# A change to a kernel

A Trainium2 kernel in Tile. Each change is traced through the code before it is run; then its result is given, and at the end why.

## The inputs

From the reference program:

~~~python
D_MODEL = 1024
BATCH = 1
SEQ = 128
DEPTH = 2
DEC_BATCH = 1
DEC_SEQ = 256
PAST_LEN = 128
GRID_W = 64
MIX_WIDTH = D_MODEL
A_WIDTH = MIX_WIDTH // 2
A_HEADS = 4
A_V_DIM = A_WIDTH // A_HEADS
A_QK_DIM = A_V_DIM // 2
B_WIDTH = MIX_WIDTH // 4
C_WIDTH = MIX_WIDTH - A_WIDTH - B_WIDTH
C_GROUPS = 4
C_GROUP_DIM = C_WIDTH // C_GROUPS
CHUNK = 128
CONV_W = 3
D_FF = 4 * D_MODEL
Q_BLOCK = 128
ROPE_BASE = 10000.0
ROPE_AXIS_DIM = A_QK_DIM // 2
IN_WIDTH = 3 * A_WIDTH + 3 * B_WIDTH + 2 * C_WIDTH
EPS = 1e-6
kernel_name = 'hybrid_diffattn_conv_chunkmlp_prefix_dit'
_drawn_inputs = setup_inputs
def setup_inputs(seed: int = 0) -> dict:
    key = jax.random.key(seed)
    ks = jax.random.split(key, 24)
    n = lambda k, s, sc: jax.random.normal(k, s, jnp.float32) * sc
    return {
        'x_prompt': n(ks[0], (BATCH, SEQ, D_MODEL), 1.0),
        'x_sample': n(ks[1], (DEC_BATCH, DEC_SEQ, D_MODEL), 1.0),
        'cache_k': n(ks[2], (DEC_BATCH, DEPTH, PAST_LEN, A_HEADS, 2 * A_QK_DIM), 1.0),
        'cache_v': n(ks[3], (DEC_BATCH, DEPTH, PAST_LEN, A_HEADS, A_V_DIM), 1.0),
        'c': n(ks[4], (DEC_BATCH, D_MODEL), 1.0),
        'c_ctx': n(ks[5], (D_MODEL,), 1.0),
        'w_mod': n(ks[6], (DEPTH, D_MODEL, 6 * D_MODEL), 0.5 * D_MODEL ** -0.5),
        'b_mod': n(ks[7], (DEPTH, 6 * D_MODEL), 0.02),
        'norm_mix': 1.0 + n(ks[8], (DEPTH, D_MODEL), 0.02),
        'norm_mlp': 1.0 + n(ks[9], (DEPTH, D_MODEL), 0.02),
        'w_in': n(ks[10], (DEPTH, D_MODEL, IN_WIDTH), D_MODEL ** -0.5),
        'lam_q1': n(ks[11], (DEPTH, A_QK_DIM), 0.1),
        'lam_k1': n(ks[12], (DEPTH, A_QK_DIM), 0.1),
        'lam_q2': n(ks[13], (DEPTH, A_QK_DIM), 0.1),
        'lam_k2': n(ks[14], (DEPTH, A_QK_DIM), 0.1),
        'subln': 1.0 + n(ks[15], (DEPTH, A_V_DIM), 0.02),
        'conv_w': n(ks[16], (DEPTH, CONV_W, B_WIDTH), CONV_W ** -0.5),
        'conv_b': n(ks[17], (DEPTH, B_WIDTH), 0.02),
        'w_s': n(ks[18], (DEPTH, C_GROUPS, CHUNK, CHUNK), CHUNK ** -0.5),
        'b_s': 1.0 + n(ks[19], (DEPTH, C_GROUPS, CHUNK), 0.02),
        'w_out': n(ks[20], (DEPTH, MIX_WIDTH, D_MODEL), MIX_WIDTH ** -0.5),
        'w_up': n(ks[21], (DEPTH, D_MODEL, D_FF), D_MODEL ** -0.5),
        'w_down': n(ks[22], (DEPTH, D_FF, D_MODEL), D_FF ** -0.5),
        'norm_final': 1.0 + n(ks[23], (D_MODEL,), 0.02),
    }
def setup_inputs(seed=0):
    import zlib
    import numpy as np
    out = dict(_drawn_inputs(seed))
    spreads = {}
    factors = {'norm_mix': 2.843,
     'norm_mlp': 4.576,
     'lam_q1': 6.32,
     'lam_k1': 6.1,
     'lam_q2': 7.442,
     'lam_k2': 8.0,
     'subln': 64.0,
     'conv_b': 24.869,
     'b_s': 25.344,
     'norm_final': 8.447,
     'cache_k': 8.0,
     'cache_v': 8.0}
    for name, (base, spread) in spreads.items():
        noise = np.random.default_rng([zlib.crc32(name.encode()), seed]).standard_normal(out[name].shape)
        drawn = base * np.exp(spread * noise) if base else spread * noise
        out[name] = __import__('jax').numpy.asarray(drawn.astype(out[name].dtype))
    for name, factor in factors.items():
        out[name] = (out[name] * factor).astype(out[name].dtype)
    return out
~~~

## The kernel

This version passes the check below.

~~~python
import heapq
import math
from contextlib import ExitStack
import concourse.bass as bass
import concourse.tile as tile
from concourse import mybir
from concourse._compat import with_exitstack
F32 = mybir.dt.float32
F32R = mybir.dt.float32r
AF = mybir.ActivationFunctionType
ALU = mybir.AluOpType
AX = mybir.AxisListType
P = 128
DM = 1024
KT = DM // P
DEPTH = 2
TP = 128
TS = 256
T = TP + TS
NH = 4
GRID_W = 64
EPS = 1e-6
FT = 4 * DM // P
HALF = FT // 2
GROUPS = ((0, 0, TP), (1, TP, T))
S_BMOD, S_NMIX, S_NMLP, S_SUBLN, S_CW, S_CB = 0, 48, 56, 64, 65, 71
S_LAYER = 73
S_FINAL = DEPTH * S_LAYER
S_ALL = S_FINAL + KT
Q0, K0, V0, GB0, GC0, XI0, U0, VS0 = 0, 512, 1024, 1536, 1792, 2048, 2304, 2560
TE = T + 2
@with_exitstack
def dit_kernel(ctx, tc, xT, cT, wmod, wmodT, wall, ck, cv, ws, lam, bs_in, small, rope, ident_in, yT, kT_out, v_out):
    nc = tc.nc
    const = ctx.enter_context(tc.tile_pool(name="const", bufs=1))
    wpool = ctx.enter_context(tc.tile_pool(name="wpool", bufs=1))
    work = ctx.enter_context(tc.tile_pool(name="work", bufs=2))
    ps = ctx.enter_context(tc.tile_pool(name="ps", bufs=1, space=bass.MemoryType.PSUM))
    ctx.enter_context(tc.manual_schedule(engines={mybir.EngineType.PE}))
    mm = nc.tensor.matmul
    c_sb = const.tile([P, KT, 2], F32, name="c_sb")
    nc.sync.dma_start(c_sb, cT)
    ident = const.tile([P, P], F32, name="ident")
    nc.scalar.dma_start(ident, ident_in)
    x = const.tile([P, KT, T], F32, name="x")
    sm = const.tile([P, S_ALL], F32, name="sm")
    nc.scalar.dma_start(sm, small)
    bs = const.tile([P, DEPTH, 2, P], F32, name="bs")
    rp = const.tile([P, 2, TS], F32, name="rp")
    ones_d = const.tile([P, P], F32, name="ones_d")
    nc.vector.memset(ones_d, 1.0 / DM)
    eps_t = const.tile([P, 1], F32, name="eps_t")
    nc.vector.memset(eps_t, EPS)
    nc.scalar.preload_act_table_set("natural_log_exp_and_others")
    sct = const.tile([P, KT, 32], F32, name="sct")
    nc.vector.memset(sct, 0.0)
    se = const.tile([P, KT, 2], F32, name="se")
    nc.scalar.activation(se, c_sb, AF.Exp, scale=-1.0)
    nc.vector.tensor_scalar_add(se, se, 1.0)
    nc.vector.reciprocal(se, se)
    nc.vector.tensor_mul(sct[:, :, 0:2], c_sb, se)
    state = {"chunk": 0}
    def raw_chunk(src):
        r = wpool.tile([P, 1024], F32, tag="raw", name="raw", bufs=6)
        nc.sync.dma_start(r, src)
        return r
    def chunk(r=None):
        i = state["chunk"]
        state["chunk"] = i + 1
        if r is None:
            r = raw_chunk(wall[i])
        else:
            nc.sync.dma_start(r, wall[i])
        hi = wpool.tile([P, 1024], F32R, tag="whi", name="whi", bufs=4)
        nc.scalar.copy(hi, r)
        lo = wpool.tile([P, 1024], F32R, tag="wlo", name="wlo", bufs=4)
        nc.vector.tensor_sub(lo, r, hi.bitcast(F32))
        return hi, lo
    queue = []
    clock = [0, 0]
    def start(gen, delay):
        clock[1] += 1
        heapq.heappush(queue, (clock[0] + delay, clock[1], gen))
    def step():
        _, _, gen = heapq.heappop(queue)
        wait = next(gen, None)
        if wait is not None:
            start(gen, wait)
    def tick(n=1):
        for _ in range(n):
            clock[0] += 1
            while queue and queue[0][0] <= clock[0]:
                step()
    def drain():
        while queue:
            clock[0] = max(clock[0], queue[0][0])
            step()
    def acc_tile(name="acc"):
        return ps.tile([P, 512], F32, tag="acc", name=name, bufs=4)
    def misc_tile(name="misc"):
        return ps.tile([P, 512], F32, tag="misc", name=name, bufs=3)
    def mm3(out, w, a, wsl, asl, first, last):
        (wh, wl), (ah, al) = w, a
        mm(out, wh[wsl], ah[asl], start=first, stop=False)
        mm(out, wh[wsl], al[asl], start=False, stop=False)
        mm(out, wl[wsl], ah[asl], start=False, stop=last)
    modv = [const.tile([P, 6, KT, 2], F32, name=f"modv{d}") for d in range(DEPTH)]
    amix = [const.tile([P, KT, 2], F32, name=f"amix{d}") for d in range(DEPTH)]
    amlp = [const.tile([P, KT, 2], F32, name=f"amlp{d}") for d in range(DEPTH)]
    def mod_done(d, v, base):
        o = d * S_LAYER + S_BMOD + v * KT
        nc.vector.tensor_add(modv[d][:, v], base, sm[:, o : o + KT].unsqueeze(2).to_broadcast([P, KT, 2]))
        if v in (1, 4):
            o = d * S_LAYER + (S_NMIX if v == 1 else S_NMLP)
            nc.vector.scalar_tensor_tensor(
                (amix if v == 1 else amlp)[d],
                modv[d][:, v],
                1.0,
                sm[:, o : o + KT].unsqueeze(2).to_broadcast([P, KT, 2]),
                ALU.add,
                ALU.mult,
            )
    wait = [2]
    def mod_products():
        for i, (d, v) in enumerate(MOD_PE):
            pm = ps.tile([P, 256], F32, tag="mod", name="pm", bufs=1)
            for kt in range(KT):
                w = raw_chunk(wmod[i, kt])
                for j in range(4):
                    mm(
                        pm[32 * j : 32 * j + 32, :],
                        sct[:, kt, :],
                        w[:, 256 * j : 256 * j + 256],
                        start=(kt == 0),
                        stop=(kt == KT - 1),
                    )
                if kt < KT - 1:
                    yield wait[0]
            tr = work.tile([P, KT, 32], F32, name="tr", tag="rtmp", bufs=1)
            nc.vector.transpose(tr.rearrange("p a b -> p (a b)"), pm)
            mod_done(d, v, tr[:, :, 0:2])
            if i < len(MOD_PE) - 1:
                yield wait[0]
    cb = const.tile([P, 2, DM], F32, name="cb")
    def spread_silu():
        for g in range(2):
            for half in range(2):
                dg = work.tile([P, 4, P], F32, name="dg", tag="e")
                for i in range(4):
                    nc.vector.tensor_scalar_mul(dg[:, i], ident, sct[:, 4 * half + i, g : g + 1])
                pb = acc_tile("pb")
                mm(pb, ones_d, dg.rearrange("p a b -> p (a b)"), start=True, stop=True)
                nc.scalar.mul(cb[:, g, 512 * half : 512 * half + 512], pb, float(DM))
    def mod_sums():
        for i, (d, v) in enumerate(MOD_DVE):
            mr = work.tile([P, KT, 2], F32, name="mr", bufs=2)
            for dt in range(KT):
                w = raw_chunk(wmodT[i, dt])
                for g in range(2):
                    junk = work.tile([P, DM], mybir.dt.bfloat16, name="junk", tag="rope", bufs=1)
                    nc.vector.scalar_tensor_tensor(
                        junk, w, 1.0, cb[:, g], ALU.mult, ALU.mult, accum_out=mr[:, dt, g : g + 1]
                    )
                if dt < KT - 1:
                    yield
            mod_done(d, v, mr)
            yield
    products = mod_products()
    sums = mod_sums()
    def until(steps, n):
        for i in range(n):
            r = next(steps)
            if i < n - 1:
                yield r
    def advance(steps, n=1):
        for _ in range(n):
            next(steps, None)
    stat = {}
    def stat_tile(dt, end=False):
        sq = work.tile([P, T], F32, name="sq", tag="tA", bufs=4)
        nc.scalar.activation(sq, x[:, dt, :], AF.Square)
        if dt == 0:
            stat["sq0"] = sq
        elif dt == 1:
            stat["acc"] = work.tile([P, T], F32, name="sacc", bufs=1)
            nc.vector.scalar_tensor_tensor(stat["acc"], stat["sq0"], 8.0 * EPS, sq, ALU.add, ALU.add)
        elif dt < KT - 1:
            nc.gpsimd.tensor_add(stat["acc"], stat["acc"], sq)
        elif end:
            stat["last"] = sq
        else:
            nc.vector.tensor_add(stat["acc"], stat["acc"], sq)
    def rsqrt_refined(y, a, ms):
        nc.vector.tensor_mul(a, y, y)
        nc.vector.scalar_tensor_tensor(a, a, -0.5, ms, ALU.mult, ALU.mult)
        nc.vector.scalar_tensor_tensor(y, a, 1.5, y, ALU.add, ALU.mult)
    def rstd_of_x(end=False):
        pm = misc_tile("pstat")
        mm(pm[:, 0:T], ones_d, stat["acc"], start=True, stop=not end)
        if end:
            mm(pm[:, 0:T], ones_d, stat["last"], start=False, stop=True)
        y = work.tile([P, T], F32, name="rstd", bufs=1)
        a = work.tile([P, T], F32, name="rtmp", tag="rtmp", bufs=1)
        nc.scalar.activation(y, pm[:, 0:T], AF.Ln)
        nc.scalar.activation(y, y, AF.Exp, scale=-0.5)
        rsqrt_refined(y, a, pm[:, 0:T])
        return y
    hh = const.tile([P, KT, TE], F32R, name="hh")
    hl = const.tile([P, KT, TE], F32R, name="hl")
    def normed(dt, rstd, scale, shift):
        t = work.tile([P, T], F32, name="t", tag="tA", bufs=4)
        for g, a, b in GROUPS:
            nc.vector.scalar_tensor_tensor(
                t[:, a:b], x[:, dt, a:b], scale[:, dt, g : g + 1], rstd[:, a:b], ALU.mult, ALU.mult
            )
        for g, a, b in GROUPS:
            nc.scalar.activation(hh[:, dt, a:b], t[:, a:b], AF.Identity, bias=shift[:, dt, g : g + 1])
        for g, a, b in GROUPS:
            nc.vector.scalar_tensor_tensor(
                hl[:, dt, a:b], t[:, a:b], shift[:, dt, g : g + 1], hh[:, dt, a:b].bitcast(F32),
                ALU.add, ALU.subtract,
            )
    def scaled(dt, scale):
        for g, a, b in GROUPS:
            nc.scalar.activation(hh[:, dt, a:b], x[:, dt, a:b], AF.Identity, scale=scale[:, dt, g : g + 1])
        for g, a, b in GROUPS:
            nc.vector.scalar_tensor_tensor(
                hl[:, dt, a:b], x[:, dt, a:b], scale[:, dt, g : g + 1], hh[:, dt, a:b].bitcast(F32),
                ALU.mult, ALU.subtract,
            )
    def shift_columns(shift):
        nc.scalar.copy(hh[:, :, T:TE], shift)
        nc.vector.tensor_sub(hl[:, :, T:TE], shift, hh[:, :, T:TE].bitcast(F32))
    def residual(dt, pacc, gate):
        for g, a, b in GROUPS:
            nc.vector.scalar_tensor_tensor(
                x[:, dt, a:b], pacc[:, a:b], gate[:, dt, g : g + 1], x[:, dt, a:b], ALU.mult, ALU.add
            )
    def proj_tiles(a, n=1, cols=T, name="acc", w=None):
        w = w or [chunk() for _ in range(n)]
        pt = [acc_tile(name) for _ in range(n)]
        for kt in range(KT):
            for i in range(n):
                mm3(pt[i][:, 0:cols], w[i], a, (slice(None), slice(kt * P, kt * P + P)),
                    (slice(None), kt, slice(0, cols)), kt == 0, kt == KT - 1)
                tick()
        return pt
    def proj_tokens(a, width, ws=()):
        out = [acc_tile("nat") for _ in range(T // P)]
        per = 1024 // width
        for c in range(KT // per):
            wh, wl = ws[c] if c < len(ws) else chunk()
            for i in range(per):
                kt = c * per + i
                cols = slice(i * width, i * width + width)
                for tt in range(T // P):
                    ah = a[0][:, kt, tt * P : tt * P + P]
                    al = a[1][:, kt, tt * P : tt * P + P]
                    o = out[tt][:, 0:width]
                    mm(o, ah, wh[:, cols], start=(kt == 0), stop=False)
                    mm(o, ah, wl[:, cols], start=False, stop=False)
                    mm(o, al, wh[:, cols], start=False, stop=(kt == KT - 1))
                    if width == 512 or tt < 2:
                        tick(1 if tt < 2 else 2)
        return out
    zp = [const.tile([P, T + 3], F32, name=f"zp{i}") for i in range(2)]
    for z in zp:
        nc.gpsimd.memset(z, 0.0)
    ZSEG = ((0, TP, 1), (TP, T, 2))
    KSEG = ((0, 0, TP, 0), (1, TP, T, 2 * TP))
    neg_lam = const.tile([P, DEPTH], F32, name="neg_lam")
    subg = const.tile([P, DEPTH], F32, name="subg")
    def lambdas(d):
        li = 0.8 - 0.6 * math.exp(-0.3 * d)
        lv = work.tile([P, 4, 64], F32, name="lv", tag="e")
        nc.sync.dma_start(lv, lam[d])
        pr = work.tile([P, 2, 64], F32, name="lpr", bufs=1)
        nc.vector.tensor_mul(pr, lv[:, 0::2, :], lv[:, 1::2, :])
        s2 = work.tile([P, 2], F32, name="ls", bufs=1)
        nc.vector.reduce_sum(s2, pr, axis=AX.X)
        nc.scalar.activation(s2, s2, AF.Exp)
        nc.vector.tensor_sub(neg_lam[:, d : d + 1], s2[:, 1:2], s2[:, 0:1])
        nc.vector.tensor_scalar_add(neg_lam[:, d : d + 1], neg_lam[:, d : d + 1], -li)
        s = d * S_LAYER + S_SUBLN
        nc.vector.tensor_scalar_mul(subg[:, d : d + 1], sm[:, s : s + 1], 1.0 - li)
    def shift_products(raws, shift, bias):
        sh = const.tile([P, KT, 32], F32, name="sh")
        nc.vector.memset(sh, 0.0)
        nc.vector.tensor_copy(sh[:, :, 0:2], shift)
        sel = const.tile([P, 2], F32, name="sel")
        nc.vector.reduce_sum(sel, ident.rearrange("p (j g) -> p g j", j=4)[:, 0:2], axis=AX.X)
        pb = misc_tile("psh")
        for r in range(2):
            for j in range(4):
                kt = 4 * r + j
                mm(pb[32 * j : 32 * j + 32, :], sh[:, kt, :], raws[:, :, kt * P : kt * P + P], start=(r == 0), stop=(r == 1))
        sb = work.tile([P, 512], F32, name="shb", tag="e")
        nc.scalar.copy(sb, pb)
        yield 3
        po = misc_tile("psb")
        for i in range(4):
            mm(po[:, 2 * i : 2 * i + 2], sb[:, i * P : i * P + P], sel, start=True, stop=True)
        nc.vector.tensor_copy(bias, po[:, 0:8].rearrange("p (i g) -> p i g", g=2))
    for d in range(DEPTH):
        lay = d * S_LAYER
        a = (hh, hl)
        if d == 0:
            raws = wpool.tile([P, 4, 1024], F32, tag="hidH", name="raws")
            advance(products, 4)
            spread_silu()
            advance(products, 4)
            w = [chunk(raws[:, i]) for i in range(2)]
            for dt in range(KT):
                nc.sync.dma_start(x[:, dt], xT[:, dt])
            for dt in range(KT):
                scaled(dt, amix[d])
            w2 = [chunk(raws[:, i]) for i in range(2, 4)]
            for dt in range(KT):
                stat_tile(dt)
            start(until(products, KT), 14)
            pre = proj_tiles(a, 2, T, "pkq", w)
            rstd = rstd_of_x()
            pre += proj_tiles(a, 2, T, "pkq", w2)
            drain()
        else:
            pre = proj_tiles(a, 2, TE, "pkq")
            rstd = rstd_of_x()
            pre += proj_tiles(a, 2, TE, "pkq")
        y = wpool.tile([P, 2, KT, T], F32R, tag="hidH", name="y") if d > 0 else None
        mix = wpool.tile([P, HALF * T], F32, tag="hidL", name="mix")
        q_t = mix[:, 0:768].rearrange("p (h t) -> p h t", h=2)
        k_t = mix[:, 768:1792].rearrange("p (h t) -> p h t", h=2)
        v_t = mix[:, 1792:3328].rearrange("p (n c) -> p n c", n=3)
        cv_t = mix[:, 3328:3840]
        wsT = mix[:, 3840:4352].rearrange("p (g t) -> p g t", g=NH)
        vsn = mix[:, 4352:5120].rearrange("p (n c) -> p n c", n=3)
        def split_y(i, yf):
            nc.scalar.copy(y[:, 0, i], yf)
            nc.vector.tensor_sub(y[:, 1, i], yf, y[:, 0, i].bitcast(F32))
        def rope_apply(t):
            rt = work.tile([P, 2, TS], F32, name="rt", tag="rope", bufs=1)
            sh, t1 = rt[:, 0], rt[:, 1]
            nc.vector.stream_shuffle(sh, t, [(i + 16) % 32 for i in range(32)])
            nc.gpsimd.tensor_mul(sh, sh, rp[:, 1])
            nc.gpsimd.tensor_mul(t1, t, rp[:, 0])
            nc.gpsimd.tensor_add(t, t1, sh)
        parts = {}
        def finish_qk(h):
            q, k = q_t[:, h % 2], k_t[:, h % 2]
            nc.sync.dma_start(k[:, TP : 2 * TP], ck[d, h])
            nc.sync.dma_start(kT_out[d, h], k[:, 0:TP])
            rope_apply(k[:, 2 * TP :])
            rope_apply(q[:, TP:T])
            qs = work.tile([P, 2, TS], F32R, name="qs")
            kh = work.tile([P, 2, T], F32R, name="kh")
            kl = work.tile([P, T], F32R, name="kl")
            lo, hi = slice(0, 64), slice(64, 128)
            for c, (own, other) in enumerate(((lo, hi), (hi, lo))):
                nc.scalar.copy(qs[own, c], q[own, TP:T])
                nc.scalar.copy(kh[own, c], k[own, TP:])
                nc.scalar.copy(kh[other, c], k[own, TP:])
                nc.vector.tensor_sub(qs[other, c], q[own, TP:T], qs[own, c].bitcast(F32))
                nc.vector.tensor_sub(kl[own], k[own, TP:], kh[own, c].bitcast(F32))
            parts[h] = qs, kh, kl
        def qk_evict(h, pk, pq, rstd):
            for g, s0, s1, off in KSEG:
                nc.vector.tensor_mul(k_t[:, h % 2, off : off + s1 - s0], pk[:, s0:s1], rstd[:, s0:s1])
            nc.vector.scalar_tensor_tensor(q_t[:, h % 2], pq[:, 0:T], 0.125, rstd, ALU.mult, ALU.mult)
        def qk_shift(h, bias):
            for g, s0, s1, off in KSEG:
                kk = k_t[:, h % 2, off : off + s1 - s0]
                nc.scalar.activation(kk, kk, AF.Identity, bias=bias[:, 2 * h, g : g + 1])
                qq = q_t[:, h % 2, s0:s1]
                nc.scalar.activation(qq, qq, AF.Identity, bias=bias[:, 2 * h + 1, g : g + 1])
        def qk_proj(h):
            (pk,) = proj_tiles(a, name="pk")
            for g, s0, s1, off in KSEG:
                nc.scalar.copy(k_t[:, h % 2, off : off + s1 - s0], pk[:, s0:s1])
            (pq,) = proj_tiles(a, name="pq")
            nc.scalar.mul(q_t[:, h % 2], pq[:, 0:T], 0.125)
            finish_qk(h)
        def attend_unit(h, u):
            nk = TP if u == 0 else T
            nm = work.tile([P, 2], F32, name="nm")
            e = work.tile([P, 2, T], F32, name="e", tag="e")
            s = work.tile([P, 2], F32, name="s")
            qs, kh, kl = parts[h]
            for c in range(2):
                sc = misc_tile("sc")
                r = slice(64 * c, 64 * c + 64)
                if u == 0:
                    mm(sc[:, 0:TP], q_t[r, h % 2, 0:TP], k_t[r, h % 2, 0:TP], start=True, stop=True)
                else:
                    cols = slice((u - 1) * P, u * P)
                    mm(sc[:, 0:T], qs[:, c, cols], kh[:, c], start=True, stop=False)
                    mm(sc[:, 0:T], qs[r, c, cols], kl[r], start=False, stop=True)
                nc.vector.tensor_reduce(nm[:, c : c + 1], sc[:, 0:nk], AX.X, ALU.max, negate=True)
                nc.scalar.activation(
                    e[:, c, 0:nk], sc[:, 0:nk], AF.Exp, bias=nm[:, c : c + 1], accum_out=s[:, c : c + 1]
                )
            nc.vector.reciprocal(s, s)
            nc.vector.tensor_scalar_mul(s[:, 1:2], s[:, 1:2], neg_lam[:, d : d + 1])
            nc.vector.tensor_scalar_mul(e[:, 1, 0:nk], e[:, 1, 0:nk], s[:, 1:2])
            nc.vector.scalar_tensor_tensor(e[:, 0, 0:nk], e[:, 0, 0:nk], s[:, 0:1], e[:, 1, 0:nk], ALU.mult, ALU.add)
            return e
        at_tiles = {}
        def transpose_unit(h, u, e):
            nk = TP if u == 0 else T
            pt = misc_tile("pt")
            for j in range(nk // P):
                nc.tensor.transpose(pt[:, j * P : j * P + P], e[:, 0, j * P : j * P + P], ident)
            if u == 0:
                at_tiles[h] = (
                    work.tile([P, P], F32, name="atp"),
                    work.tile([P, 3, TS], F32, name="ats"),
                )
                nc.scalar.copy(at_tiles[h][0], pt[:, 0:P])
            else:
                nc.scalar.copy(
                    at_tiles[h][1][:, :, (u - 1) * P : u * P], pt[:, 0:T].rearrange("p (j q) -> p j q", j=3)
                )
        def attend_out(h):
            atp, ats = at_tiles[h]
            cols = slice(h * P, h * P + P)
            po = misc_tile("po")
            mm(po[:, 0:TP], v_t[:, 0, cols], atp, start=True, stop=True)
            for j, vv in enumerate((cv_t[:, cols], v_t[:, 1, cols], v_t[:, 2, cols])):
                mm(po[:, TP:T], vv, ats[:, j, :], start=(j == 0), stop=(j == 2))
            sq = work.tile([P, T], F32, name="osq", bufs=1)
            nc.scalar.activation(sq, po[:, 0:T], AF.Square)
            return po, sq
        def attend_norm(h, po, sq):
            pm = misc_tile("pms")
            mm(pm[:, 0:T], ones_d, sq, start=True, stop=True)
            ms = work.tile([P, T], F32, name="oms", bufs=1)
            nc.scalar.activation(ms, pm[:, 0:T], AF.Identity, bias=eps_t, scale=float(DM // P))
            r = work.tile([P, T], F32, name="orr", bufs=1)
            nc.scalar.activation(r, ms, AF.Ln)
            nc.scalar.activation(r, r, AF.Exp, scale=-0.5)
            rsqrt_refined(r, sq, ms)
            yf = work.tile([P, T], F32, name="yf", tag="tA", bufs=4)
            nc.vector.scalar_tensor_tensor(yf, po[:, 0:T], subg[:, d : d + 1], r, ALU.mult, ALU.mult)
            split_y(h, yf)
        def attention(h, u):
            e = attend_unit(h, u)
            yield 12
            transpose_unit(h, u, e)
            if u == 2:
                yield 6
                po, sq = attend_out(h)
                yield 4
                attend_norm(h, po, sq)
        def conv(ct):
            (pg,) = proj_tiles(a, name="pgc")
            gc = work.tile([P, T], F32, name="gc", tag="tB", bufs=2)
            nc.scalar.copy(gc, pg[:, 0:T])
            (px,) = proj_tiles(a, name="pxi")
            z = zp[ct]
            for s0, s1, off in ZSEG:
                nc.vector.tensor_mul(z[:, s0 + off : s1 + off], px[:, s0:s1], gc[:, s0:s1])
            w = lambda i: sm[:, lay + S_CW + 2 * i + ct : lay + S_CW + 2 * i + ct + 1]
            b = sm[:, lay + S_CB + ct : lay + S_CB + ct + 1]
            cz = work.tile([P, T + 1], F32, name="cz", tag="tB", bufs=2)
            nc.gpsimd.tensor_scalar(cz, z[:, 0 : T + 1], w(0), b, ALU.mult, ALU.add)
            nc.vector.scalar_tensor_tensor(cz, z[:, 1 : T + 2], w(1), cz, ALU.mult, ALU.add)
            nc.vector.scalar_tensor_tensor(cz, z[:, 2 : T + 3], w(2), cz, ALU.mult, ALU.add)
            (pb,) = proj_tiles(a, name="pgb")
            yf = work.tile([P, T], F32, name="yf", tag="tA", bufs=4)
            for s0, s1, off in ZSEG:
                nc.vector.tensor_mul(yf[:, s0:s1], pb[:, s0:s1], cz[:, s0 + off - 1 : s1 + off - 1])
            split_y(NH + ct, yf)
        def chunk_mlp_tokens():
            nat = proj_tokens(a, 256)
            for i, pt in enumerate(nat):
                nc.scalar.copy(vsn[:, i, :], pt[:, 0:256])
        def chunk_mlp(ct):
            (pu,) = proj_tiles(a, name="pu")
            pm = misc_tile("pmix")
            for g2 in range(2):
                g = 2 * ct + g2
                for i in range(3):
                    mm(pm[64 * g2 : 64 * g2 + 64, i * P : i * P + P], vsn[:, i, 64 * g : 64 * g + 64], wsT[:, g, :],
                       start=True, stop=True)
            mx = work.tile([P, 3, P], F32, name="mx", tag="tB", bufs=2)
            nc.vector.tensor_add(
                mx, pm[:, 0:T].rearrange("p (a b) -> p a b", a=3),
                bs[:, d, ct].unsqueeze(1).to_broadcast([P, 3, P]),
            )
            yf = work.tile([P, T], F32, name="yf", tag="tA", bufs=4)
            nc.vector.tensor_mul(yf, pu[:, 0:T], mx.rearrange("p a b -> p (a b)"))
            split_y(NH + 2 + ct, yf)
        bias = work.tile([P, 4, 2], F32, name="bias", bufs=1)
        if d > 0:
            for i in range(4):
                nc.vector.tensor_copy(bias[:, i], pre[i][:, T:TE])
        for h in range(2):
            qk_evict(h, pre[2 * h], pre[2 * h + 1], rstd)
        vw = [chunk() for _ in range(2)]
        for dt in range(KT):
            normed(dt, rstd, amix[d], modv[d][:, 0])
        if d == 0:
            nc.sync.dma_start(rp, rope)
            nc.sync.dma_start(bs, bs_in)
        nc.sync.dma_start(cv_t, cv[d])
        nc.sync.dma_start(wsT, ws[d])
        def first_heads():
            if d == 0:
                yield from shift_products(raws, modv[0][:, 0], bias)
            nc.vector.tensor_scalar_mul(bias[:, 1::2], bias[:, 1::2], 0.125)
            for h in range(2):
                qk_shift(h, bias)
                finish_qk(h)
            if d == 0:
                for i in range(DEPTH):
                    lambdas(i)
        start(first_heads(), 1)
        for h in range(NH):
            for u in range(3):
                start(attention(h, u), 20 + 8 * (3 * h + u) + (4 if h > 1 else 0))
        if d == 0:
            wait[0] = 5
            start(products, 2)
        nat = proj_tokens(a, 512, vw)
        for i, pt in enumerate(nat):
            nc.scalar.copy(v_t[:, i, :], pt)
        nc.sync.dma_start(v_out[d], v_t[:, 0, :])
        if d == 0:
            y = wpool.tile([P, 2, KT, T], F32R, tag="hidH", name="y")
        for h in range(2, NH):
            qk_proj(h)
        for ct in range(2):
            conv(ct)
        chunk_mlp_tokens()
        for ct in range(2):
            chunk_mlp(ct)
        drain()
        shift_columns(modv[d][:, 3])
        def finish_mixer(dt, pt):
            residual(dt, pt, modv[d][:, 2])
            scaled(dt, amlp[d])
            stat_tile(dt)
        order = (4, 5, 6, 7, 0, 1, 2, 3)
        for i0 in range(0, KT, 2):
            wts = [chunk() for _ in range(2)]
            outs = [acc_tile("po2") for _ in range(2)]
            for n, kt in enumerate(order):
                for i in range(2):
                    mm3(outs[i][:, 0:T], wts[i], (y[:, 0], y[:, 1]), (slice(None), slice(kt * P, kt * P + P)),
                        (slice(None), kt, slice(None)), n == 0, n == KT - 1)
            for i in range(2):
                finish_mixer(i0 + i, outs[i])
        rstd = None
        for f in range(2):
            ah = wpool.tile([P, HALF, T], F32R, tag="hidH", name="ah")
            al = wpool.tile([P, HALF, T], F32R, tag="hidL", name="al")
            for i0 in range(0, HALF, 2):
                n = 2 if i0 == 0 and f == 0 else 1
                for i1 in range(i0, i0 + 2, n):
                    pts = proj_tiles(a, n, TE, "pup")
                    if rstd is None:
                        rstd = rstd_of_x()
                    for i, pt in enumerate(pts, i1):
                        r = work.tile([P, T], F32, name="relu", tag="tA", bufs=4)
                        ub = work.tile([P, 2], F32, name="ub")
                        nc.vector.tensor_copy(ub, pt[:, T:TE])
                        nc.vector.tensor_mul(r, pt[:, 0:T], rstd)
                        for g, s0, s1 in GROUPS:
                            nc.scalar.activation(r[:, s0:s1], r[:, s0:s1], AF.Relu, bias=ub[:, g : g + 1])
                        nc.scalar.activation(r, r, AF.Square)
                        nc.scalar.copy(ah[:, i], r)
                        nc.vector.tensor_sub(al[:, i], r, ah[:, i].bitcast(F32))
                if i0 % 4 >= UP_SKIP[2 * d + f]:
                    advance(sums)
            if f == 1 and d + 1 < DEPTH:
                shift_columns(modv[d + 1][:, 0])
            for dt in range(KT):
                pt = acc_tile("pdn")
                for c in range(2):
                    w = chunk()
                    for k in range(8):
                        kt = c * 8 + k
                        mm3(pt[:, 0:T], w, (ah, al), (slice(None), slice(k * P, k * P + P)),
                            (slice(None), kt, slice(None)), kt == 0, kt == HALF - 1)
                    if d == 0:
                        advance(sums)
                residual(dt, pt, modv[d][:, 5])
                if f == 1:
                    last = d + 1 == DEPTH
                    if not last:
                        scaled(dt, amix[d + 1])
                    stat_tile(dt, last)
                    if last:
                        g = sm[:, S_FINAL + dt : S_FINAL + dt + 1]
                        nc.scalar.activation(x[:, dt], x[:, dt], AF.Identity, scale=g)
    rstd = rstd_of_x(True)
    for dt in range(KT):
        eng = nc.gpsimd if dt in (2, 5, 7) else nc.vector
        eng.tensor_mul(x[:, dt], x[:, dt], rstd)
        nc.sync.dma_start(yT[dt], x[:, dt])
UP_SKIP = (0, 0, 0, 0)
MOD_PE = ((0, 1), (0, 0), (0, 2), (0, 3), (0, 4))
MOD_DVE = ((0, 5), (1, 1), (1, 0), (1, 2), (1, 3), (1, 4), (1, 5))
_OUTS = [((KT, P, T), "float32"), ((DEPTH, NH, P, TP), "float32"), ((DEPTH, TP, 512), "float32")]
def _tiles(w, cols):
    import numpy as np
    return np.ascontiguousarray(w[:, cols : cols + P].reshape(KT, P, P).transpose(1, 0, 2)).reshape(P, 1024)
def _pack(inp):
    import numpy as np
    A = {k: np.asarray(v) for k, v in inp.items()}
    xt = np.concatenate([A["x_prompt"][0], A["x_sample"][0]], 0).T
    out = {"xT": xt.reshape(KT, P, T).transpose(1, 0, 2)}
    out["cT"] = np.stack([A["c_ctx"], A["c"][0]], 1).reshape(KT, P, 2).transpose(1, 0, 2)
    wm = A["w_mod"].reshape(DEPTH, KT, P, 6, KT, 4, 32)
    out["wmod"] = np.stack([wm[d, :, :, v].transpose(0, 1, 3, 2, 4) for d, v in MOD_PE]).reshape(-1, KT, P, 1024)
    wm = A["w_mod"].reshape(DEPTH, DM, 6, KT, P)
    out["wmodT"] = np.stack([wm[d, :, v].transpose(1, 2, 0) for d, v in MOD_DVE])
    chunks = []
    for d in range(DEPTH):
        w = A["w_in"][d]
        kq = [_tiles(w, base + h * P) for h in range(NH) for base in (K0, Q0)]
        wv = w[:, V0 : V0 + 512].reshape(4, 2, P, 512).transpose(0, 2, 1, 3)
        ahead = 4
        chunks += kq[:ahead] + list(wv.reshape(4, P, 1024)) + kq[ahead:]
        for ct in range(2):
            for base in (GC0, XI0, GB0):
                chunks.append(_tiles(w, base + ct * P))
        wv = w[:, VS0 : VS0 + 256].reshape(2, 4, P, 256).transpose(0, 2, 1, 3)
        chunks += list(wv.reshape(2, P, 1024))
        for ct in range(2):
            chunks.append(_tiles(w, U0 + ct * P))
        for i in range(KT):
            chunks.append(_tiles(A["w_out"][d], i * P))
        for f in range(2):
            for i in range(HALF):
                chunks.append(_tiles(A["w_up"][d], (f * HALF + i) * P))
            for dt in range(KT):
                for c in range(2):
                    r0 = f * 2048 + c * 1024
                    chunks.append(_tiles(A["w_down"][d][r0 : r0 + 1024], dt * P))
    out["wall"] = np.stack(chunks)
    out["ck"] = A["cache_k"][0].transpose(0, 2, 3, 1)
    out["cv"] = A["cache_v"][0].reshape(DEPTH, P, 512)
    out["ws"] = A["w_s"].transpose(0, 3, 1, 2)
    small = np.zeros((P, S_ALL), np.float32)
    lam = np.stack([A[n] for n in ("lam_q1", "lam_k1", "lam_q2", "lam_k2")], 1)
    out["lam"] = np.broadcast_to(lam[:, None], (DEPTH, P, 4, 64))
    out["bs"] = np.repeat(A["b_s"].reshape(DEPTH, 2, 2, P), 64, 2).transpose(2, 0, 1, 3)
    col = lambda v: v.reshape(-1, P).T
    for d in range(DEPTH):
        o = d * S_LAYER
        small[:, o + S_BMOD : o + S_BMOD + 48] = col(A["b_mod"][d])
        small[:, o + S_NMIX : o + S_NMIX + 8] = col(A["norm_mix"][d])
        small[:, o + S_NMLP : o + S_NMLP + 8] = col(A["norm_mlp"][d])
        small[:, o + S_SUBLN] = A["subln"][d]
        small[:, o + S_CW : o + S_CW + 6] = col(A["conv_w"][d])
        small[:, o + S_CB : o + S_CB + 2] = col(A["conv_b"][d])
    small[:, S_FINAL:] = col(A["norm_final"])
    out["small"] = small
    inv = (10000.0 ** (-np.arange(0, 32, 2, dtype=np.float32) / np.float32(32))).astype(np.float32)
    tok = np.arange(TS)
    ang = np.stack([(tok // GRID_W).astype(np.float32)[None] * inv[:, None],
                    (tok % GRID_W).astype(np.float32)[None] * inv[:, None]])
    cos, sin = np.cos(ang), np.sin(ang)
    cs = np.stack([cos, cos], 1).reshape(64, TS)
    sn = np.stack([-sin, sin], 1).reshape(64, TS)
    out["rope"] = np.stack([np.tile(cs, (2, 1)), np.tile(sn, (2, 1))], 1).astype(np.float32)
    out["ident"] = np.eye(P, dtype=np.float32)
    return {k: np.ascontiguousarray(v) for k, v in out.items()}
def kernel(**inputs):
    import numpy as np
    import concourse.bacc as bacc
    from concourse.bass_utils import run_bass_kernel_spmd
    packed = _pack(inputs)
    nc = bacc.Bacc("TRN2", target_bir_lowering=False, num_devices=1)
    arrays, args = {}, []
    for name, a in packed.items():
        arrays[f"in_{name}_dram"] = a
        args.append(nc.dram_tensor(f"in_{name}_dram", a.shape, mybir.dt.from_np(a.dtype), kind="ExternalInput").ap())
    for i, (shape, dtype) in enumerate(_OUTS):
        args.append(nc.dram_tensor(f"out_{i}_dram", shape, mybir.dt.from_np(np.dtype(dtype)), kind="ExternalOutput").ap())
    with tile.TileContext(nc) as tc:
        dit_kernel(tc, *args)
    r = run_bass_kernel_spmd(nc, [arrays], core_ids=[0]).results[0]
    y = r["out_0_dram"].reshape(DM, T).T
    y_prompt = np.ascontiguousarray(y[:TP])[None]
    y_sample = np.ascontiguousarray(y[TP:])[None]
    new_k = np.ascontiguousarray(r["out_1_dram"].transpose(0, 3, 1, 2))[None]
    new_v = r["out_2_dram"].reshape(1, DEPTH, TP, NH, P)
    return y_prompt, y_sample, new_k, new_v
~~~

## The check

Each version is built for the chip and then run in the instruction-level simulator with its race detector on. The run must end, and the outputs must be finite and agree with the reference within bounds. A version can fail by a data race, a semaphore race, a deadlock, NaN or inf, wrong values, a read of memory that it has not written, or a refusal by the build. The simulator fills memory that was never written with NaN and refuses most reads of bytes that still belong to an earlier tile. Tile gives a tile its slot at its first write; tiles of one tag take their slots in the order in which the code first writes them, while other ready work may be reordered; a deadlock over slots is found when the kernel is built. The race detector takes semaphore waits and drains, with what follows from them, as order. Queue order serves between TensorE's matmuls and transposes, except in the row-tile case below; on another engine it does not order a compute instruction's write after an earlier compute instruction's read, whatever the distance. It also counts as data races, when nothing orders them, two engines on one PSUM bank and 32-partition quadrant, reads included; two matmuls from different row tiles of one tiling mode into one bank and quadrant; and two Pool instructions in which different Q7 cores both read or both write the same 16 partitions, the cores being counted from each operand's start partition. A wait on an engine's compute instruction covers its earlier compute instructions. Most reads of SBUF or PSUM bytes last written under another tensor's name are refused, padding included.

## Change 1, to the kernel above

~~~diff
--- before.py
+++ after.py
@@ -143,24 +143,27 @@
                 yield wait[0]
     cb = const.tile([P, 2, DM], F32, name="cb")
     def spread_silu():
+        yield 60
         for g in range(2):
             for half in range(2):
                 dg = work.tile([P, 4, P], F32, name="dg", tag="e")
                 for i in range(4):
                     nc.vector.tensor_scalar_mul(dg[:, i], ident, sct[:, 4 * half + i, g : g + 1])
-                pb = acc_tile("pb")
+                pb = misc_tile("pb")
                 mm(pb, ones_d, dg.rearrange("p a b -> p (a b)"), start=True, stop=True)
                 nc.scalar.mul(cb[:, g, 512 * half : 512 * half + 512], pb, float(DM))
+                yield 8
     def mod_sums():
         for i, (d, v) in enumerate(MOD_DVE):
             mr = work.tile([P, KT, 2], F32, name="mr", bufs=2)
             for dt in range(KT):
                 w = raw_chunk(wmodT[i, dt])
-                for g in range(2):
-                    junk = work.tile([P, DM], mybir.dt.bfloat16, name="junk", tag="rope", bufs=1)
-                    nc.vector.scalar_tensor_tensor(
-                        junk, w, 1.0, cb[:, g], ALU.mult, ALU.mult, accum_out=mr[:, dt, g : g + 1]
-                    )
+                junk = work.tile([P, DM], mybir.dt.bfloat16, name="junk", tag="rope", bufs=1)
+                nc.vector.scalar_tensor_tensor(
+                    junk, w, 1.0, cb[:, 0], ALU.mult, ALU.mult, accum_out=mr[:, dt, 0:1]
+                )
+                nc.gpsimd.tensor_mul(w, w, cb[:, 1])
+                nc.scalar.activation(w, w, AF.Copy, accum_out=mr[:, dt, 1:2])
                 if dt < KT - 1:
                     yield
             mod_done(d, v, mr)
@@ -289,6 +292,7 @@
         nc.vector.tensor_copy(sh[:, :, 0:2], shift)
         sel = const.tile([P, 2], F32, name="sel")
         nc.vector.reduce_sum(sel, ident.rearrange("p (j g) -> p g j", j=4)[:, 0:2], axis=AX.X)
+        yield 16
         pb = misc_tile("psh")
         for r in range(2):
             for j in range(4):
@@ -306,9 +310,7 @@
         a = (hh, hl)
         if d == 0:
             raws = wpool.tile([P, 4, 1024], F32, tag="hidH", name="raws")
-            advance(products, 4)
-            spread_silu()
-            advance(products, 4)
+            advance(products, KT)
             w = [chunk(raws[:, i]) for i in range(2)]
             for dt in range(KT):
                 nc.sync.dma_start(x[:, dt], xT[:, dt])
@@ -317,7 +319,7 @@
             w2 = [chunk(raws[:, i]) for i in range(2, 4)]
             for dt in range(KT):
                 stat_tile(dt)
-            start(until(products, KT), 14)
+            start(until(products, KT), 8)
             pre = proj_tiles(a, 2, T, "pkq", w)
             rstd = rstd_of_x()
             pre += proj_tiles(a, 2, T, "pkq", w2)
@@ -496,6 +498,9 @@
         for h in range(2):
             qk_evict(h, pre[2 * h], pre[2 * h + 1], rstd)
         vw = [chunk() for _ in range(2)]
+        if d == 0:
+            shifts = shift_products(raws, modv[0][:, 0], bias)
+            next(shifts)
         for dt in range(KT):
             normed(dt, rstd, amix[d], modv[d][:, 0])
         if d == 0:
@@ -505,7 +510,7 @@
         nc.sync.dma_start(wsT, ws[d])
         def first_heads():
             if d == 0:
-                yield from shift_products(raws, modv[0][:, 0], bias)
+                yield from shifts
             nc.vector.tensor_scalar_mul(bias[:, 1::2], bias[:, 1::2], 0.125)
             for h in range(2):
                 qk_shift(h, bias)
@@ -513,13 +518,14 @@
             if d == 0:
                 for i in range(DEPTH):
                     lambdas(i)
-        start(first_heads(), 1)
+        start(first_heads(), 1 if d > 0 else 12)
         for h in range(NH):
             for u in range(3):
-                start(attention(h, u), 20 + 8 * (3 * h + u) + (4 if h > 1 else 0))
+                start(attention(h, u), (20 if d > 0 else 34) + (8 if d > 0 else 7) * (3 * h + u) + (4 if h > 1 else 0))
         if d == 0:
             wait[0] = 5
             start(products, 2)
+            start(spread_silu(), 1)
         nat = proj_tokens(a, 512, vw)
         for i, pt in enumerate(nat):
             nc.scalar.copy(v_t[:, i, :], pt)
~~~

### Trace

1. The diff, hunk by hunk.
   - `spread_silu` becomes a generator. It yields 60 first and 8 after each of four blocks, its PSUM tile moves from tag `acc` (4) to `misc` (3), and `dg` stays in `work` under tag `e` with the pool's 2 slots.
   - `mod_sums`: column 1 moves to a Pool multiply in place on `w` plus a ScalarE Copy with `accum_out`.
   - `shift_products` gets a `yield 16` before `psh`.
   - The d == 0 opening advances products by KT, and `until` starts at delay 8.
   - `shifts` is created and its first part run before `normed`. `first_heads` resumes it.
   - `first_heads` delay is 12 at d == 0, and attention delays are 34 + 7n (+4 for h > 1), with n = 3h + u. `spread_silu()` starts at delay 1.

2. Pool multiply: `nc.gpsimd.tensor_mul(w, w, cb[:, 1])` has all operands in SBUF, which is legal for GpSimd. Both reads and the write start at partition 0, so each Q7 core stays on its own 16 partitions. ScalarE then reads the result and rewrites `w` in place, a cross-engine dependency that Tile tracks. The DVE reads `w` before the Pool overwrites it, a WAR that is also tracked. `mr[:, dt, 1:2]` and `mr[:, dt, 0:1]` are disjoint columns, all written before `mod_done(d, v, mr)`.

3. Is `cb` complete before `mod_sums` reads it? Its first reader is `advance(sums)` in the up projection of d == 0. The `drain()` after `chunk_mlp` comes earlier and runs every queued generator to its end, so both groups and halves of `cb` are written in code order.

4. Products: `advance(products, KT)` takes 8 nexts. The first item (0,1) yields 7 times within and once after `mod_done`, so `amix[0]` exists before `scaled`. `until(products, KT)` then finishes (0,0) by the `drain()`, giving `modv[0][:, 0]` before `shift_products` copies it. These orders hold.

5. `shifts`: `next(shifts)` runs up to `yield 16`, whose value is discarded. `first_heads` resumes at C+12, where C is the clock at the starts, and writes `psh` by matmul. It yields 3, and at C+15 does `psb`, the bias copy, `qk_shift`, `finish_qk` and `lambdas`. `raws` is read at C+12. The next `hidH` tile, `y`, comes after `proj_tokens`, which makes 8 × (1+1+2) = 32 ticks, so at C+32. `finish_qk` at C+15 precedes attention at C+34.

6. k_t/q_t reuse. Unit (0,0) at 34 reads `k_t[:, 0]`, and `qk_proj(2)` overwrites it after tick 40. Unit (1,0) at 55 reads `k_t[:, 1]`, overwritten after tick 56. Both reads come first in code. Unit (1,2), at 69, falls after `finish_qk(3)` at 64. It reads only `parts[1]`, held in rotating tiles with 2 slots. The writes to `parts[3]` wait for that unit's matmuls. The PE does not read `parts[3]` before 108 and (1,2)'s own work can be scheduled past those writes, so there is no cycle here.

7. Tag `e`, 2 slots. At d == 0 the units run at 34, 41, 48, 55, 62, 69, 80, 87, 94, 101, 108, 115. Each `e` is last read by its transpose 12 ticks later: 46, 53, 60, 67, 74, 81, 92, and so on. Attention alone never has more than two live tiles. For instance, at 48 the tile of 34 has been transposed at 46.

8. `spread_silu` is popped at C+1 and yields 60, so its blocks run at 61, 69, 77 and 85. Does each `dg` find a slot?
   - At 61: the tile of 48 was transposed at 60, and only that of 55 is live. `dg` fits, and its matmul is in the same block. The tile of 62 then takes the slot after that matmul.
   - At 77: the tile of 62 was transposed at 74, and only that of 69 is live. It fits.
   - At 85: the tile of 69 was transposed at 81, and only that of 80 is live. It fits.

9. At 69 two heap entries share the time. Unit (1,2) has n = 5, hence 34 + 35 = 69, and its sequence number was given when it was started. `spread_silu` was pushed again at 61 by `start(gen, wait)` with a larger `clock[1]`. The heap compares time and then sequence number, so attention(1,2) goes first. Its `attend_unit` writes an `e`. The tile of unit (1,1), written at 62, is transposed only at 74. Both slots of tag `e` are now live.

10. The second `dg` is then written by `nc.vector.tensor_scalar_mul(dg[:, i], ident, ...)` and needs a slot. The older tile, (1,1)'s, is freed only after `nc.tensor.transpose(pt..., e[:, 0, ...], ident)` at 74. Next in code is `mm(pb, ones_d, dg...)`, at 69. `tc.manual_schedule(engines={mybir.EngineType.PE})` keeps the PE in written order, so `mm(pb)` precedes that transpose. The chain is: `dg` waits for the transpose, the transpose stands behind `mm(pb)`, and `mm(pb)` waits for `dg`. Reordering DVE or ScalarE work cannot help, since the cycle runs through the PE order and the slot.

11. Could the clock differ, so that 69 is not shared? `tick` adds one at a time and serves all due entries. The count from C is 32 (tokens), 48, 64 (two `qk_proj`), then `conv(0)`'s first projection covers 65 to 72. Tick 69 is therefore an ordinary tick there, before 74, and no `drain` lies between. The coincidence is fixed.

12. `misc`, 3 slots, at 69: `po` of head 0 is held from 66 (48+12+6) to 70. Two `sc` tiles and `pb` pass through the other two slots, each released by reads that need no later matmul, `pb` apart from its wait on `dg`. No second fault here.

13. Weighing: the new arithmetic and the early reads close. What remains is the tag `e` cycle at C+69, which needs no particular schedule and would be met while the build allocates slots, before any simulated value. The forecast is a deadlock found by the build.

Verdict before the run: it deadlocks (chance of passing: 6 in 100).

### Result

The version deadlocked.

~~~text
DeadlockException: Deadlock detected!
Tile raw_1385 (needed by I-1386, InstDMACopy from kernel.py::65) is waiting for a slot of tag 'raw' (without tag= or offset=, a tile's tag is its name) of pool 'wpool' (bufs=6); all of that tag's slots are held by raw_1132, raw_1175, raw_1233, raw_1286, raw_1338, raw_1375.
Tile dg_1101 (needed by I-1102, InstTensorScalarPtr from kernel.py::151) is waiting for a slot of tag 'e' of pool 'work' (bufs=2); all of that tag's slots are held by e_1085, e_990.
Tile whi_1377 (needed by I-1378, InstTensorCopy from kernel.py::75) is waiting for a slot of tag 'whi' (without tag= or offset=, a tile's tag is its name) of pool 'wpool' (bufs=4); all of that tag's slots are held by whi_1046, whi_1142, whi_1216, whi_1302.
If the tiles on a line above must be live at the same time, raise bufs= for their tag or give some of them another tag.
  line 687, in kernel: with tile.TileContext(nc) as tc:
~~~

## Trying a fix

Steps 9 and 10 found this. The message's `dg_1101`, at `C+69`, waits on tag `e` while `e_990`, of unit (1,1), and `e_1085`, of unit (1,2), hold both slots. The `raw_1385` and `whi_1377` waits likely follow. `yield 8` sets the collision; 7 moves it.

~~~diff
--- before.py
+++ after.py
@@ -153,5 +153,5 @@
                 mm(pb, ones_d, dg.rearrange("p a b -> p (a b)"), start=True, stop=True)
                 nc.scalar.mul(cb[:, g, 512 * half : 512 * half + 512], pb, float(DM))
-                yield 8
+                yield 7
     def mod_sums():
         for i, (d, v) in enumerate(MOD_DVE):
~~~

The blocks now run at C+61, 68, 75 and 82, each after the transpose at 60, 67, 74 or 81 and before the next unit, so one `e` tile is live and `dg` fits. At 68 `pb` shares `misc` with head 0's `po`, leaving a slot that passes through. No space is added. The main remaining risk is the untested ScalarE Copy with `accum_out` in `mod_sums`, or another slot wait later that this deadlock hid. Chance of passing: 85 in 100.

The patched version passed the check.

The pass confirms that running the later blocks one, two and three ticks earlier breaks the cycle. The patch cures the fault and keeps the whole change; each block follows a transpose by a single tick, so it stays tied to the delays. The owners given for `e_990` and `e_1085` are likely, not printed. That `raw` and `whi` waits follow fits the pass. The patched version was not run on a chip.

## Why change 1 failed

The deciding rule is that a slot wait must not end only at a PE instruction that the code writes after the matmul which needs the new tile. It comes from the slots of a tag together with the written PE order that `manual_schedule` keeps. Before the change `spread_silu()` used the same tag, but ran before any attention unit was started, so no unit's tile could hold a slot.

On a chip. The build stops while the instructions are being ordered, so no program exists and nothing reaches a chip.

The trace in hindsight. The forecast of a deadlock found by the build was right. Steps 9 and 10 decided it: the tie and its heap order, then the cycle through a transpose written later. Recounted, the ticks they use hold. The message settles that both slots of the tag are held by `e` tiles when a `dg` tile asks; that it is the second block's `dg`, at C+69, and which units own the slots, is likely, not printed. The pass of the patched version, where only the spacing of the blocks differs, fits that reading. It also shows that the new arithmetic of `mod_sums` and the early reads hold in the check.

To carry over. When a generator that takes a rotating tile is moved among others on the same tag, list each tile's write and last-read tick, ties included, and check that no wanted slot is released only by a PE instruction written after the new tile's own matmul.
